# A change to a kernel

A Trainium2 kernel in raw Bass. Each change is traced through the code before it is run; then its result is given, and at the end why.

## The inputs

From the reference program:

~~~python
D_MODEL = 1024
BATCH = 1
SEQ = 256
DEPTH = 2
GRID_W = 64
CTX_LEN = 256
N_SUB = 3
D_FF = 2816
NA_HEADS = 8
NA_HEAD_DIM = 64
NA_KH = 8
NA_KW = 16
ML_HEADS = 4
ML_HEAD_DIM = 128
ML_CHUNK = 128
ROPE_THETA = 10000.0
SG_CHUNK = 128
SG_WIDTH = 2048
SG_GROUPS = 8
NA_WIDTH = NA_HEADS * NA_HEAD_DIM
ML_WIDTH = ML_HEADS * ML_HEAD_DIM
MIX_WIDTH = NA_WIDTH + ML_WIDTH
N_GATES = 4 * ML_HEADS
P_EVEN = 3 * NA_WIDTH + 4 * ML_WIDTH + N_GATES
SPLITS = (NA_WIDTH, 2 * NA_WIDTH, 3 * NA_WIDTH, 3 * NA_WIDTH + ML_WIDTH, 3 * NA_WIDTH + 2 * ML_WIDTH,
          3 * NA_WIDTH + 3 * ML_WIDTH, 3 * NA_WIDTH + 4 * ML_WIDTH)
N_EVEN = (DEPTH + 1) // 2
N_ODD = DEPTH // 2
EPS = 1e-6
HEAD_DIM = 64
BLOCK = 128
A_HEADS = 8
A_KV_HEADS = 2
WINDOW = 128
B_HEADS = 8
FOX_BIAS_INIT = 3.0
C_HEADS = 8
IDX_HEADS = 4
IDX_DIM = 64
DSA_TOPK_MAX = 256
D_HEADS = 8
MLA_Q_RANK = 256
MLA_KV_RANK = 128
MLA_NOPE = 64
MLA_ROPE = 32
MLA_V = 64
N_EXPERTS = 16
N_GROUPS = 4
TOPK_GROUPS = 1
def setup_inputs(seed=0):
    out = dict(first_inputs(seed))
    for name, value in second_inputs(seed + 1).items():
        if name != "x":
            out[name + "_2"] = value
    return out
def setup_inputs(seed=0):
    import zlib
    import numpy as np
    out = dict(_drawn_inputs(seed))
    spreads = {}
    factors = {'na_rpb': 8.0,
     'ml_head_g': 4.599,
     'sg_ln_g': 4.643,
     'sg_ln_b': 8.0,
     'even_b_f_2': 64.0,
     'even_sinks_2': 5.742,
     'odd_q_norm_2': 8.0,
     'odd_kv_norm_2': 8.0}
    for name, (base, spread) in spreads.items():
        noise = np.random.default_rng([zlib.crc32(name.encode()), seed]).standard_normal(out[name].shape)
        drawn = base * np.exp(spread * noise) if base else spread * noise
        out[name] = jnp.asarray(drawn.astype(out[name].dtype))
    for name, factor in factors.items():
        out[name] = (out[name] * factor).astype(out[name].dtype)
    return out
~~~

## The kernel

This version passes the check below. Parts that the changes do not touch are left out, as marked.

~~~python
from contextlib import ExitStack
import numpy as np
import concourse.bass as bass
from concourse import mybir
F32 = mybir.dt.float32
F32R = mybir.dt.float32r
ALU = mybir.AluOpType
ACT = mybir.ActivationFunctionType
AX = mybir.AxisListType
P = 128
D = 1024
KC = 8
T = 256
DFF = 2816
NF = 22
TILES = 16
SLAB = TILES * P
NR = 4
NB = 3
NM = 3
BIG = 1e30
ALPHA = float(4 ** 0.25)
class Queue:
    def __init__(self, sem, live):
        self.sem, self.n, self.live, self.waited = sem, 0, live, {}
        self.last = None
    def wait(self, *after):
        for tok in after:
            if tok is not None and self.waited.get(tok[0].name, 0) < tok[1]:
                self.waited[tok[0].name] = tok[1]
                if self.live is not None:
                    self.live.wait_ge(tok[0], tok[1])
    def op(self, fn, *after, inc=True):
        self.wait(*after)
        if self.live is not None:
            ins = fn(self.live)
            if inc:
                ins.then_inc(self.sem, 1)
        if not inc:
            return None
        self.n += 1
        self.last = (self.sem, self.n)
        return self.last
    def seq(self, fn, *after):
        return self.op(fn, self.last, *after)
    def dma(self, out, in_, slot, *after):
        self.wait(*after)
        if self.live is not None:
            self.live.dma_start(out, in_).then_inc(slot[0], 16)
        slot[1] += 16
        return (slot[0], slot[1])
class Memory:
    def __init__(self, nc, ctx):
        self.nc, self.ctx, self.found = nc, ctx, {}
    def sem(self, name):
        if name not in self.found:
            self.found[name] = self.ctx.enter_context(self.nc.semaphore(name))
        return self.found[name]
    def sbuf(self, name, shape, dt, where):
        if name not in self.found:
            self.found[name] = (where or self.ctx).enter_context(self.nc.sbuf_tensor(name, shape, dt))
        return self.found[name]
    def psum(self, name):
        if name not in self.found:
            self.found[name] = self.ctx.enter_context(self.nc.psum_tensor(name, [P, 512], F32))
        return self.found[name]
def walk(mem, dram, kinds, order, name=None, live=None):
    sem = mem.sem
    def sb(name, shape, dt=F32, where=None):
        return mem.sbuf(name, shape, dt, where)
    pe, act, dve, pool, sp = (Queue(sem("s_" + n), live if n == name else None)
                              for n in ("pe", "act", "dve", "pool", "sp"))
    V, A, pv, pa = dve.seq, act.seq, dve.op, act.op
    bank = [mem.psum(f"bank{i}") for i in range(8)]
    bank_free = [None] * 8
    turn = [0]
    def next_bank():
        b = turn[0] % 8
        turn[0] += 1
        return b
    raw = [sb(f"raw{i}", [P, SLAB]) for i in range(NR)]
    wh = [sb(f"wh{i}", [P, SLAB], F32R) for i in range(NB)]
    wl = [sb(f"wl{i}", [P, SLAB], F32R) for i in range(NB)]
    raw_slot = [[sem(f"s_raw{i}"), 0] for i in range(NR)]
    X = sb("X", [P, KC, 2 * T])
    hh = sb("hh", [P, KC, 2 * T], F32R)
    hl = sb("hl", [P, KC, 2 * T], F32R)
    MV = sb("MV", [P, 3, 72])
    GV = sb("GV", [P, 2, KC])
    HG = sb("HG", [P, 2, KC])
    sq = sb("sq", [P, 2, 512])
    rs = sb("rs", [P, 512])
    cslot = {}
    def const(name, shape, where=None, view=None, after=()):
        t = sb("c_" + name, shape, F32, where)
        cslot[name] = [sem("s_c_" + name), 0]
        tok = pool.dma(t[:], view if view is not None else dram[name], cslot[name], *after)
        return t, tok
    ident, t_ident = const("ident", [P, P])
    cvec, t_cvec = const("cvec", [P, KC, 2])
    bmod, t_bmod = const("bmod", [P, 2, 72])
    ng, t_ng = const("ng", [P, 7, KC])
    lng, t_lng = const("lng", [P, 8, KC])
    x_slot = [sem("s_x"), 0]
    t_x = pool.dma(X[:], dram["xT"], x_slot)
    ones = sb("ones", [P, P])
    t_ones = dve.op(lambda e: e.memset(ones[:], 1.0))
    landed, done, used = {}, {}, {}
    state = dict(fetched=0, split=0, tile=0, host=0)
    def fetch(upto):
        while state["fetched"] < min(upto, len(kinds)):
            i = state["fetched"]
            if i >= NR and i - NR not in done:
                return
            landed[i] = sp.dma(raw[i % NR][:], dram["wstream"][i], raw_slot[i % NR],
                               done[i - NR] if i >= NR else None)
            state["fetched"] += 1
    def split(upto):
        while state["split"] < min(upto, len(kinds)):
            i = state["split"]
            fetch(i + 1)
            if i not in landed:
                return
            if kinds[i] == "split":
                j = n_split[i]
                if j >= NB and split_of[j - NB] not in used:
                    return
                r, h, l = raw[i % NR], wh[j % NB], wl[j % NB]
                t = pa(lambda e: e.activation(h[:], r[:], ACT.Copy), landed[i], used[split_of[j - NB]] if j >= NB else None)
                done[i] = pv(lambda e: e.tensor_tensor(l[:], r[:], h[:].bitcast(F32), ALU.subtract), t)
            state["split"] += 1
            fetch(i + 1 + NR)
    split_of = [i for i, k in enumerate(kinds) if k == "split"]
    n_split = [kinds[:i].count("split") for i in range(len(kinds))]
    def tiles(names, kind="split"):
        i, at = divmod(state["tile"], TILES)
        if at == 0:
            order.append((kind, []))
        assert order[-1][0] == kind and at + len(names) <= TILES, (at, names)
        order[-1][1].extend(names)
        state["tile"] += len(names)
        split(i + NR)
        c = slice(at * P, (at + len(names)) * P)
        ends = at + len(names) == TILES
        if kind == "raw":
            return raw[i % NR][:, c], None, landed.get(i), ends, i
        j = n_split[i] % NB if kinds else 0
        return wh[j][:, c], wl[j][:, c], done.get(i), ends, i
    def pad():
        n = -state["tile"] % TILES
        if n:
            order[-1][1].extend([None] * n)
            i = state["tile"] // TILES
            state["tile"] += n
            used[i] = (pe.sem, pe.n)
    def mm(out, lhsT, rhs, start, stop, *after, inc=False):
        return pe.op(lambda e: e.matmul(out, lhsT, rhs, start=start, stop=stop, skip_group_check=True),
                     *after, inc=inc)
    def wmm(name, out, xh, xl, start, stop, *after):
        if state["tile"] % TILES == 0:
            more_mods(state["host"])
        h, l, tok, ends, i = tiles([name])
        mm(out, h, xh, start, False, tok, *after)
        mm(out, h, xl, False, False)
        t = mm(out, l, xh, False, stop, inc=ends or stop)
        if ends:
            used[i] = t
        return t
    def wmov(names, out, xh, xl, start, stop, *after):
        h, l, tok, ends, i = tiles(names)
        for j in range(len(out)):
            mm(out[j], xh[j], h, start, False, tok, *after)
            mm(out[j], xl[j], h, False, False)
            t = mm(out[j], xh[j], l, False, stop, inc=(ends or stop) and j == len(out) - 1)
        if ends:
            used[i] = t
        return t
    def to_parts(dst_h, dst_l, src, *after):
        t = pa(lambda e: e.activation(dst_h, src, ACT.Copy), *after)
        return pv(lambda e: e.tensor_tensor(dst_l, src, dst_h.bitcast(F32), ALU.subtract), t)
    def bc(ap, n):
        return ap.unsqueeze(1).to_broadcast([P, n, ap.shape[-1]])
    t_sc = pa(lambda e: e.activation(cvec[:], cvec[:], ACT.Silu), t_cvec)
    mod_tok = [None]
    early = ExitStack()
    macc = sb("macc", [P, 2, 2, D], F32, early)
    mring = sb("mring", [P, NM, D], F32, early)
    mods = [(l, term, k) for l in range(2) for term in range(9) for k in range(KC)]
    mod_slot = [[sem(f"s_mod{i}"), 0] for i in range(NM)]
    mod_sum, mod_landed, mod_at = [], [], [0]
    macc_read = [None, None]
    def mod_fetch(n, *after):
        if n < len(mods):
            l, term, k = mods[n]
            mod_landed.append(pool.dma(mring[:, n % NM, :], dram["wmod"][l, P * k:P * k + P, D * term:D * term + D],
                                       mod_slot[n % NM], *after))
    for n in range(NM):
        mod_fetch(n)
    def mod_block():
        n = mod_at[0]
        mod_at[0] += 1
        l, term, k = mods[n]
        a, src = term % 2, mring[:, n % NM, :]
        for who in range(2 if l == 0 and term < 6 else 1):
            acc, c = macc[:, a, who, :], cvec[:, k, who:who + 1]
            if k == 0:
                t = pv(lambda e: e.tensor_scalar(acc, src, c, None, ALU.mult), mod_landed[n], t_sc, macc_read[a])
            else:
                t = pv(lambda e: e.scalar_tensor_tensor(acc, src, c, acc, ALU.mult, ALU.add), mod_landed[n], dve_acc[who])
            dve_acc[who] = t
        mod_fetch(n + NM, t)
        if k == KC - 1:
            mod_sum.append((l, term, t))
    dve_acc = [None, None]
    def mod_sums():
        while mod_sum:
            l, term, t_acc = mod_sum.pop(0)
            a = term % 2
            for who in range(2 if l == 0 and term < 6 else 1):
                for half in range(2):
                    b = next_bank()
                    for m in range(4):
                        o = P * (4 * half + m)
                        t = mm(bank[b][:, P * m:P * m + P], macc[:, a, who, o:o + P], ones[:], True, True, t_acc, t_ones,
                               bank_free[b], inc=m == 3)
                    c = slice(KC * term + 4 * half, KC * term + 4 * half + 4)
                    bank_free[b] = mod_tok[0] = pv(lambda e: e.tensor_tensor(
                        MV[:, l if who == 0 else 2, c], bank[b][:, 0:512:P], bmod[:, l, c], ALU.add), t, t_bmod)
            macc_read[a] = t
    def more_mods(n):
        if n:
            mod_sums()
        for _ in range(min(n, len(mods) - mod_at[0])):
            mod_block()
    def mods_until(l, term):
        while mod_at[0] < 8 * (9 * l + term):
            more_mods(1)
        mod_sums()
    def mvec(w, term):
        return MV[:, w, KC * term:KC * term + KC]
    def at(t, k):
        return t[k] if isinstance(t, list) else t
    def ssq(n, t_in):
        b = next_bank()
        free = {}
        for k in range(KC):
            t = pa(lambda e: e.activation(sq[:, k % 2, 0:n], X[:, k, 0:n], ACT.Square), at(t_in, k), free.get(k - 2))
            free[k] = mm(bank[b][:, 0:n], ones[:], sq[:, k % 2, 0:n], k == 0, k == KC - 1, t, t_ones, bank_free[b],
                         inc=True)
        return b, free[KC - 1]
    def inv_root(b, n, scale, eps, t):
        t = V(lambda e: e.tensor_scalar(rs[:, 0:n], bank[b][:, 0:n], scale, eps, ALU.mult, ALU.add), t)
        bank_free[b] = t
        t = pa(lambda e: e.activation(rs[:, 0:n], rs[:, 0:n], ACT.Sqrt), t)
        return V(lambda e: e.reciprocal(rs[:, 0:n], rs[:, 0:n]), t)
    free_h = [None]
    def norm_mod(g, terms, n, t_in, tmp):
        for w, (row, _, s_scale) in enumerate(terms):
            t_gv = V(lambda e: e.scalar_tensor_tensor(GV[:, w, :], mvec(row, s_scale), 1.0, ng[:, g, :], ALU.add, ALU.mult),
                     t_ng, mod_tok[0], act.last)
        b, t = ssq(n, t_in)
        t_rs = inv_root(b, n, 1.0 / D, 1e-6, t)
        units = [(k, w) for k in range(KC) for w in range(len(terms))]
        t_part, t_h = {}, [None] * KC
        for u in range(len(units) + 1):
            if u < len(units):
                k, w = units[u]
                c = slice(T * w, T * w + T)
                row, s_shift, _ = terms[w]
                t = pv(lambda e: e.scalar_tensor_tensor(tmp[:, u % 4, :], X[:, k, c], GV[:, w, k:k + 1], rs[:, c],
                                                        ALU.mult, ALU.mult), t_rs, t_part.get(u - 4))
                t_part[u] = pa(lambda e: e.activation(hh[:, k, c], tmp[:, u % 4, :], ACT.Identity,
                                                      bias=mvec(row, s_shift)[:, k:k + 1]), t, free_h[0])
            if u:
                k, w = units[u - 1]
                c = slice(T * w, T * w + T)
                row, s_shift, _ = terms[w]
                t_h[k] = t_part[u - 1] = pv(lambda e: e.scalar_tensor_tensor(
                    hl[:, k, c], tmp[:, (u - 1) % 4, :], mvec(row, s_shift)[:, k:k + 1], hh[:, k, c].bitcast(F32),
                    ALU.add, ALU.subtract), t_part[u - 1])
        return t_h
    uid = [0]
    def ffn(l, j, t_in, terms, n):
        with ExitStack() as ph:
            uid[0] += 1
            u = uid[0]
            parts = [8, 7, 7] if n == 2 * T else [NF]
            with ExitStack() as pre:
                tmp = sb(f"tmp{u}", [P, 4, T], F32, pre)
                t_h = norm_mod(3 * l + (0 if j == 0 else 2), [(r, 3 * q, 3 * q + 1) for r, q in terms], n, t_in, tmp)
            H = sb(f"H{u}", [P, parts[0], n], F32R, ph)
            L = sb(f"L{u}", [P, parts[0], n], F32R, ph)
            s = sb(f"s{u}", [P, 2, n], F32, ph)
            f = sb(f"f{u}", [P, 2, n], F32, ph)
            sf, ff = {}, {}
            y_done = None
            x_done = [None] * KC
            for half, nf in enumerate(parts):
                ht = {}
                f0 = sum(parts[:half])
                for i in range(nf):
                    fi = f0 + i
                    ba, bb = next_bank(), next_bank()
                    for b, c0 in ((ba, 0), (bb, NF)):
                        for k in range(KC):
                            t = wmm(("fin", l, j, c0 + fi, k), bank[b][:, 0:n], hh[:, k, 0:n], hl[:, k, 0:n],
                                    k == 0, k == KC - 1, t_h[k], bank_free[b])
                    q = fi % 2
                    bank_free[ba] = ts = pa(lambda e, q=q, ba=ba: e.activation(s[:, q, :], bank[ba][:, 0:n], ACT.Silu),
                                            t, sf.get(fi - 2))
                    bank_free[bb] = sf[fi] = tf = pv(lambda e, q=q, bb=bb: e.tensor_tensor(
                        f[:, q, :], s[:, q, :], bank[bb][:, 0:n], ALU.mult), ts, t, ff.get(fi - 2))
                    ht[i] = ff[fi] = to_parts(H[:, i, :], L[:, i, :], f[:, q, :], tf, y_done)
                if half == 0:
                    mods_until(l, 6 * j + 3)
                    for w, (r, q) in enumerate(terms):
                        t_hg = V(lambda e: e.tensor_scalar(HG[:, w, :], mvec(r, 3 * q + 2), 0.5, None, ALU.mult), mod_tok[0])
                for d in range(KC):
                    b = next_bank()
                    for i in range(nf):
                        t = wmm(("fout", l, j, f0 + i, d), bank[b][:, 0:n], H[:, i, :], L[:, i, :],
                                i == 0, i == nf - 1, ht[i], bank_free[b])
                    y_done = t
                    for w in range(len(terms)):
                        c = slice(T * w, T * w + T)
                        t = pv(lambda e: e.scalar_tensor_tensor(
                            X[:, d, c], bank[b][:, c], HG[:, w, d:d + 1], X[:, d, c], ALU.mult, ALU.add), t, t_hg, x_done[d])
                    bank_free[b] = x_done[d] = t
            free_h[0] = y_done
        return x_done
    def attention(name, ph, heads, kinds_, host=None):
        nmax = P * max(kd[1](1) for kd in kinds_)
        E = sb(f"E_{name}", [P, 3, nmax], F32, ph)
        ET = sb(f"ET_{name}", [P, 2, nmax], F32, ph)
# ... lines 335 to 337 left out
        te, tt, tc, tp = {}, {}, {}, {}
        def first(u):
            (logits, keys, _, _, sinks, _), qb, h = units[u]
            n = P * keys(qb)
# ... lines 342 to 344 left out
            t = pv(lambda e: e.tensor_reduce(mx, bank[b][:, 0:n], AX.X, ALU.max), t)
            if sinks is None:
                t = pv(lambda e: e.tensor_scalar(nm, mx, -1.0, None, ALU.mult), t)
            else:
                t = pv(lambda e: e.tensor_scalar(nm, mx, sinks[0][:, h:h + 1], -1.0, ALU.max, ALU.mult), t, sinks[1])
            bank_free[b] = te[u] = pa(lambda e: e.activation(E[:, u % 3, 0:n], bank[b][:, 0:n], ACT.Exp, bias=nm, accum_out=sm),
                                      t, tt.get(u - 3))
        def second(u):
            (_, keys, _, _, _, _), qb, h = units[u]
            nk = keys(qb)
            b = 2 + u % 2
            for k in range(nk):
                tt[u] = pe.op(lambda e, k=k: e.transpose(bank[b][:, P * k:P * k + P], E[:, u % 3, P * k:P * k + P], ident[:]),
                              te[u], t_ident, bank_free[b], inc=k == nk - 1)
            bank_free[b] = tc[u] = pa(lambda e: e.activation(ET[:, u % 2, 0:P * nk], bank[b][:, 0:P * nk], ACT.Copy),
                                      tt[u], tp.get(u - 2))
        def third(u):
            (_, keys, values, out, sinks, t_v), qb, h = units[u]
# ... lines 363 to 367 left out
            if h == heads - 1:
                nm, sm, rc = (st[:, r, u + 1 - heads:u + 1] for r in (1, 2, 3))
                t = te[u]
                if sinks is not None:
                    t = pv(lambda e: e.tensor_tensor(rc, nm, sinks[0][:], ALU.add), t)
                    t = pa(lambda e: e.activation(rc, rc, ACT.Exp), t)
                    t = pv(lambda e: e.tensor_tensor(sm, sm, rc, ALU.add), t)
                t = pv(lambda e: e.reciprocal(rc, sm), t)
# ... lines 376 to 379 left out
        for u in range(len(units) + 3):
            if u < len(units):
                first(u)
            if 2 <= u < len(units) + 2:
                second(u - 2)
            if u >= 3:
                third(u - 3)
            if host is not None:
                host()
        return bank_free[5], tp[len(units) - 1]
    def turn_out(Y, t_y):
        t_h = []
        for c in range(KC):
            b = next_bank()
            for q in range(2):
                t = pe.op(lambda e, c=c, q=q, b=b: e.transpose(bank[b][:, P * q:P * q + P], Y[:, q, P * c:P * c + P], ident[:]),
                          t_y, t_ident, bank_free[b], inc=q == 1)
            bank_free[b] = t = to_parts(hh[:, c, 0:T], hl[:, c, 0:T], bank[b][:, 0:T], t, free_h[0])
            t_h.append(t)
        return t_h
    def project(name, chunks, c0, n, t_in, evac):
        for m in range(chunks):
            b = next_bank()
            for k in range(KC):
                t = wmm((name, c0 + m, k), bank[b][:, 0:n], hh[:, k, 0:n], hl[:, k, 0:n], k == 0, k == KC - 1, at(t_in, k),
                        bank_free[b])
            bank_free[b] = evac(m, bank[b], t)
        return t
    def project_tok(name, c0, ncol, blocks, t_in, evac):
        bs = [next_bank() for _ in range(blocks)]
        nt = ncol // P
        for k in range(KC):
            t = wmov([(name, c0 + m, k) for m in range(nt)], [bank[b][:, 0:ncol] for b in bs],
                     [hh[:, k, P * q:P * q + P] for q in range(blocks)],
                     [hl[:, k, P * q:P * q + P] for q in range(blocks)], k == 0, k == KC - 1, at(t_in, k),
                     *(bank_free[b] for b in bs))
        for q, b in enumerate(bs):
            bank_free[b] = evac(q, bank[b], t)
        return t
    def out_proj(name, t_h, evac, nk=KC, h=None, l=None):
        x_done = []
        for d in range(KC):
            b = next_bank()
            for k in range(nk):
                rh, rl = (hh[:, k, 0:T], hl[:, k, 0:T]) if h is None else (h[:, k, :], l[:, k, :])
                t = wmm((name, d, k), bank[b][:, 0:T], rh, rl, k == 0, k == nk - 1, at(t_h, k), bank_free[b])
            bank_free[b] = evac(d, bank[b], t)
            x_done.append(bank_free[b])
        free_h[0] = t
        return x_done
    mods_until(0, 2)
    state["host"] = 4
    t_X = ffn(0, 0, t_x, [(0, 0), (2, 0)], 2 * T)
    state["host"] = 0
    mods_until(1, 9)
    early.close()
    with ExitStack() as mx:
        Y = sb("Y", [P, 2, D], F32, mx)
        with ExitStack() as ph:
            tmp = sb("tmpm", [P, 4, T], F32, ph)
            t_h = norm_mod(1, [(0, 3, 4), (2, 3, 4)], 2 * T, t_X, tmp)
        t_ph = [act.last, dve.last]
        with ExitStack() as ph:
            qT = sb("qT", [P, 4, T], F32, ph)
            kT = sb("kT", [P, 4, 2 * T], F32, ph)
            vt = sb("vt", [P, 4, 512], F32, ph)
            bias = sb("bias", [P, 2, 2, T], F32, ph)
            nmask, t_nm = const("namask", [P, 2, T], ph, after=t_ph)
            bslot = [[sem(f"s_bias{i}"), 0] for i in range(2)]
            project("min", 4, 0, T, t_h, lambda m, b, t: V(lambda e: e.tensor_scalar(
                qT[:, m, :], b[:, 0:T], 0.125, None, ALU.mult), t))
            project("min", 4, 4, 2 * T, t_h, lambda m, b, t: V(lambda e: e.tensor_copy(kT[:, m, :], b[:]), t))
            project_tok("min", 8, 512, 4, t_h, lambda q, b, t: A(lambda e: e.activation(vt[:, q, :], b[:], ACT.Copy), t))
            t_qk, t_v = dve.last, act.last
            btok = {}
            def bias_load(u, *after):
                qb, h = divmod(u, 8)
                btok[u] = pool.dma(bias[:, 0, u % 2, :], dram["nabias"][:, h, qb, :], bslot[u % 2], *after)
            bias_load(0, *t_ph)
            bias_load(1, *t_ph)
            na_sum = {}
            def na_bias(u):
                na_sum[u] = pv(lambda e: e.tensor_tensor(bias[:, 1, u % 2, :], bias[:, 0, u % 2, :], nmask[:, u // 8, :], ALU.add),
                               btok[u], t_nm, na_sum.get(("read", u - 2)))
                if u + 2 < 16:
                    bias_load(u + 2, na_sum[u])
            def na_logits(h, qb, b):
                u = 8 * qb + h
                r = slice(64 * (h % 2), 64 * (h % 2) + 64)
                t = mm(bank[b][:], qT[r, h // 2, P * qb:P * qb + P], kT[r, h // 2, :], True, True, t_qk, bank_free[b],
                       inc=True)
                if u == 0:
                    na_bias(0)
                t = na_sum["read", u] = pv(lambda e: e.tensor_tensor(bank[b][:, 0:T], bank[b][:, 0:T], bias[:, 1, u % 2, :], ALU.add),
                                           t, na_sum[u])
                if u < 15:
                    na_bias(u + 1)
                return t
# ... lines 478 to 480 left out
        with ExitStack() as ph:
# ... lines 482 to 484 left out
            def kt(ch, h):
                o = T + P * (h % 2)
                return X[:, 2 * ch + h // 2, o:o + P]
# ... lines 488 to 492 left out
            mlm, t_mlm = const("mlmask", [P, 2, P], ph, after=t_ph)
            hg, t_hg = const("headg", [P, 512], ph, view=dram["headg"].partition_broadcast(P), after=t_ph)
            IR = sb("mIR", [4, 2, 512], F32, ph)
            FR = sb("mFR", [4, 2, 512], F32, ph)
            t1 = sb("mt1", [4, 2, 512], F32, ph)
            BR = sb("mBR", [4, 2, 512], F32, ph)
            MR = sb("mMR", [4, 2, 512], F32, ph)
            CR, AR, WR, ER = IR, FR, t1, BR
# ... lines 501 to 504 left out
            CC = sb("mCC", [P, 96], F32, ph)
            APB = sb("mAPB", [P, 2, 4, 4], F32, ph)
            CT = sb("mCT", [P, 8, 129], F32, ph)
            r1 = sq[:].rearrange("p a (b t) -> p (a b) t", b=2)
            W = sb("mW", [P, 3, P], F32, ph)
            SW = sb("mSW", [P, 3, P], F32, ph)
            QS = rs[:, 0:3 * P].rearrange("p (a b) -> p a b", b=P)
            KS = sb("mKS", [P, 3, P], F32, ph)
            dn = sb("mdn", [P, 4, 2], F32, ph)
            ss = sb("mss", [P, 3, 8], F32, ph)
            def gate_rows(b, t):
                for d in range(2):
                    A(lambda e, d=d: e.activation(IR[:, d, :], b[32 * d:32 * d + 4, :], ACT.Identity,
                                                  bias=gb[32 * d:32 * d + 4, :]), t, t_gb, *t_ph)
                    t2 = A(lambda e, d=d: e.activation(FR[:, d, :], b[64 + 32 * d:68 + 32 * d, :], ACT.Identity,
                                                       bias=gb[64 + 32 * d:68 + 32 * d, :]))
                return t2
# ... lines 522 to 530 left out
            def rotate(src, t_src):
                for hp in range(2):
                    b = next_bank()
                    t = mm(bank[b][:].rearrange("p (h t) -> p h t", h=2), swap[:], src[:, 2 * hp:2 * hp + 2, 0:T],
                           True, True, t_src, t_swap, bank_free[b], inc=True)
                    bank_free[b] = pv(lambda e: e.tensor_tensor(
                        r1[:, 2 * hp:2 * hp + 2, :], bank[b][:].rearrange("p (h t) -> p h t", h=2), bc(cs[:, 1, :], 2), ALU.mult),
                        t, t_cs, dve.last if hp == 0 else None)
                V(lambda e: e.tensor_tensor(src[:, :, 0:T], src[:, :, 0:T], bc(cs[:, 0, :], 4), ALU.mult))
                return V(lambda e: e.tensor_tensor(src[:, :, 0:T], src[:, :, 0:T], r1[:], ALU.add))
# ... lines 541 to 554 left out
                    def view(R, d=d, lo=lo, hi=hi):
                        return R[:, d, lo:hi] if d == 0 else R[:, d, lo:hi][:, ::-1]
                    def end(R, d=d, lo=lo, hi=hi):
                        return R[:, d, hi - 1:hi] if d == 0 else R[:, d, lo:lo + 1]
# ... lines 559 to 615 left out
            def scaled_keys(u):
                step, d, h = u
                ch = seqs[d][step]
                col = 12 * (4 * d + ch) + h
                n = len(k_tok)
                k_tok[u] = (n, pv(lambda e: e.tensor_scalar(KS[:, n % 3, :], kt(ch, h), CC[:, col + 4:col + 5], None, ALU.mult),
                                  t_kt, t_cc, k_read[n - 3] if n >= 3 else None))
            def outer(u):
                step, d, h = u
                n, t = k_tok[u]
                b = next_bank()
                t = mm(bank[b][:, 0:129], KS[:, n % 3, :], va[:, seqs[d][step], h, :], True, True, t, t_va, t_va1, bank_free[b], inc=True)
                k_read.append(t)
                return b, t
            def update(u, b, t):
                step, d, h = u
                x = 4 * d + h
                bank_free[b] = ct_tok[x] = pv(lambda e: e.scalar_tensor_tensor(
                    CT[:, x, :], CT[:, x, :], APB[:, d, step, h:h + 1], bank[b][:, 0:129], ALU.mult, ALU.add), t, t_ap,
                    ct_read[x], ct_tok[x])
# ... lines 636 to 662 left out
            def scores(i):
                b, j = sbank[i], i % 3
                bank_free[b] = t_sw[i] = pv(lambda e: e.tensor_tensor(SW[:, j, :], W[:, j, :], bank[b][:, 2 * P:3 * P], ALU.mult),
                                            t_exp[i], t_qs[i], num[i - 3][1] if i >= 3 else None)
            def numerator(i):
                step, d, h = units[i]
                ch, x, j = seqs[d][step], 4 * d + h, i % 3
                b = next_bank()
                mm(bank[b][:, 0:129], SW[:, j, :], va[:, ch, h, :], True, False, t_sw[i], t_va, t_va1, bank_free[b])
                t = ct_read[x] = mm(bank[b][:, 0:129], QS[:, j, :], CT[:, x, :], False, True, ct_tok[x], t_qs[i], inc=True)
                num[i] = (b, t)
                t_abs[i] = pa(lambda e: e.activation(dn[:, i % 4, 0:1], bank[b][:, 128:129], ACT.Abs), t, y_tok.get(i - 4))
                if step < 3:
                    out[units[i]] = outer(units[i])
# ... lines 677 to 716 left out
        t_X = out_proj("mout", t_h, lambda d, b, t: V(lambda e: e.scalar_tensor_tensor(
            X[:, d, 0:T], b[:, 0:T], mvec(0, 5)[:, d:d + 1], X[:, d, 0:T], ALU.mult, ALU.add), t))
    t_X = ffn(0, 1, t_X, [(0, 2)], T)
    t_X = ffn(1, 0, t_X, [(1, 0)], T)
    with ExitStack() as ph:
        tp = [act.last, dve.last, pe.last]
        tmp = sb("tmps", [P, KC, T], F32, ph)
# ... lines 724 to 730 left out
        t_h = norm_mod(4, [(1, 3, 4)], T, t_X, tmp)
# ... lines 732 to 765 left out
        t_X = out_proj("sgout", t_z, lambda d, b, t: V(lambda e: e.scalar_tensor_tensor(
            X[:, d, 0:T], b[:, 0:T], mvec(1, 5)[:, d:d + 1], X[:, d, 0:T], ALU.mult, ALU.add), t), 16, zh, zl)
    t_X = ffn(1, 1, t_X, [(1, 2)], T)
    def scaled_parts(g, bias, t_rs, parts):
        t_x, t_s, t_h = [], [], []
        for k in range(KC + 1):
# ... lines 772 to 784 left out
    t_X, t_h = scaled_parts(ng[:, 6, :], None, inv_root(b, T, 1.0 / D, 1e-6, t), True)
    def layer_norm(i, t_in, parts=False):
        b = next_bank()
        for k in range(KC):
            t = mm(bank[b][:, 0:T], ones[:], X[:, k, 0:T], k == 0, k == KC - 1, at(t_in, k), t_ones, bank_free[b], inc=k == KC - 1)
        bank_free[b] = t = V(lambda e: e.tensor_scalar(rs[:, T:2 * T], bank[b][:, 0:T], 1.0 / D, None, ALU.mult), t)
        t_c = [pv(lambda e: e.tensor_tensor(X[:, k, 0:T], X[:, k, 0:T], rs[:, T:2 * T], ALU.subtract), t) for k in range(KC)]
        b, t = ssq(T, t_c)
        return scaled_parts(lng[:, i, :], lng[:, 4 + i, :], inv_root(b, T, 1.0 / D, 1e-5, t), parts)
    def residual(d, b, t):
        return V(lambda e: e.scalar_tensor_tensor(X[:, d, 0:T], X[:, d, 0:T], ALPHA, b[:, 0:T], ALU.mult, ALU.add), t)
    queues = (pe, act, dve, pool, sp)
    def either(fn, flag, t_flag, tokens):
        for q in (pe, act, dve):
            q.wait(t_flag)
        def now():
            return ([(q.n, q.last, dict(q.waited)) for q in queues], list(bank_free), dict(state), dict(landed), dict(done),
                    dict(used), [x[1] for x in raw_slot], len(order), len(order[-1][1]), list(tokens))
        def back(was):
            for q, (n, last, waited) in zip(queues, was[0]):
                q.n, q.last, q.waited = n, last, dict(waited)
            bank_free[:], tokens[:] = was[1], was[9]
            for d, w in zip((state, landed, done, used), was[2:6]):
                d.clear()
                d.update(w)
            for x, value in zip(raw_slot, was[6]):
                x[1] = value
            del order[was[7]:]
            del order[-1][1][was[8]:]
# ... lines 814 to 832 left out
    def moe(l, t_in):
        with ExitStack() as ph:
# ... lines 835 to 839 left out
            R = [sb(f"R{l}_{i}", [P, 2, 16], F32, ph) for i in range(6)]
# ... lines 841 to 850 left out
            XG = sb(f"XG{l}", [P, KC, T], F32, ph)
            YG = sb(f"YG{l}", [P, 2, D], F32, ph)
            PT = sb(f"PT{l}", [P, 2 * T], F32, ph)
            gG = sb(f"gG{l}", [4, T], F32, ph)
            gB = sb(f"gB{l}", [P, 2, T], F32, ph)
            H = sb(f"mH{l}", [P, 8, T], F32, ph)
# ... lines 857 to 875 left out
            V(lambda e: e.tensor_reduce(gs[:, 0, :], pr[:], AX.X, ALU.max))
            def pick(src, dst, n, tmp):
                V(lambda e: e.tensor_reduce(sm[:, 0, :], src, AX.X, ALU.max))
                V(lambda e: e.tensor_tensor(tmp, src, sm[:, 0, :].unsqueeze(2).to_broadcast([P, 2, n]), ALU.is_equal))
                V(lambda e: e.tensor_tensor(tmp, tmp, bc(first[:, 0:n], 2), ALU.mult), t_first)
                V(lambda e: e.tensor_reduce(sm[:, 1, :], tmp, AX.X, ALU.max))
                V(lambda e: e.tensor_tensor(dst, tmp, sm[:, 1, :].unsqueeze(2).to_broadcast([P, 2, n]), ALU.is_equal))
# ... lines 883 to 885 left out
            def g16(i):
                return gs[:, i, :].unsqueeze(2).to_broadcast([P, 8, 4])
# ... lines 888 to 914 left out
            def group(g, n):
                S = n // P
                turn4 = [0]
                def small_bank():
                    turn4[0] += 1
                    return turn4[0] % 4
# ... lines 921 to 1005 left out
    def scope_end():
        return [act.last, dve.last, pe.last]
    with ExitStack() as mx:
        tp = scope_end()
        Y = sb("Y2", [P, 2, D], F32, mx)
# ... lines 1011 to 1024 left out
        def scaled(dst):
            return lambda m, b, t: V(lambda e: e.tensor_scalar(dst[:, m, :], b[:, 0:T], 0.125, None, ALU.mult), t, *tp)
# ... lines 1027 to 1049 left out
        bank_free[b] = t_cc = V(lambda e, b=b: e.tensor_copy(cc[:], bank[b][:, 0:16].rearrange("p (q h) -> p q h", q=2)), t)
        def sw_logits(h, qb, b):
            n = P * (qb + 1)
            r = slice(64 * (h // 4), 64 * (h // 4) + 64)
            t = mm(bank[b][:, 0:n], qa[r, h % 4, P * qb:P * qb + P], ka[r, 0:n], True, True, t_qk, bank_free[b], inc=True)
            slope = -float(np.float32(2.0) ** np.float32(-(h + 1)))
            return pv(lambda e: e.scalar_tensor_tensor(bank[b][:, 0:n], swm[:, qb, 0:n], slope, bank[b][:, 0:n], ALU.mult, ALU.add),
                      t, t_swm)
        def fo_logits(h, qb, b):
            n = P * (qb + 1)
            r = slice(64 * (h % 2), 64 * (h % 2) + 64)
            mm(bank[b][:, 0:n], qb_[r, h // 2, P * qb:P * qb + P], kb_[r, h // 2, 0:n], True, False, t_qk, bank_free[b])
            t = mm(bank[b][:, 0:n], s8[:, h, :], fr[:, 2, 0:n], False, True, t_cum, t_s8, inc=True)
            return pv(lambda e: e.scalar_tensor_tensor(bank[b][:, 0:n], bank[b][:, 0:n], cc[:, qb, h:h + 1], cam[:, qb, 0:n],
                                                       ALU.add, ALU.add), t, t_cam, t_cc)
# ... lines 1065 to 1070 left out
        t_h = turn_out(Y, t)
        t_X = out_proj("wo0", t_h, residual)
    t_X, _ = layer_norm(0, t_X)
    t_X = moe(0, t_X)
    t_X, t_h = layer_norm(1, t_X, True)
    with ExitStack() as mx:
        tp = scope_end()
        Y = sb("Y3", [P, 2, D], F32, mx)
# ... lines 1079 to 1106 left out
        rt = sb("o_rt", [P, 2, T], F32, mx)
        def selection(t_in):
            V(lambda e: e.memset(onT[:], 1.0), *tp)
            t_rl = {}
# ... lines 1111 to 1149 left out
        def pump(n):
            for _ in range(n):
                next(steps[0], None)
        def taken(dst, scale=None, n=0):
            def evac(m, b, t):
                t = pa(lambda e: e.activation(dst(m), b[:, 0:T], ACT.Copy, scale=scale or 1.0), t, *tp)
                if n:
                    pump(n)
                return t
            return evac
# ... lines 1160 to 1162 left out
        def vw_evac(q, b, t):
            V(lambda e: e.tensor_copy(vw[:, q, :], b[:, 0:P]), t, *tp)
            return V(lambda e: e.tensor_scalar(wi[:, q, :], vw[:, q, 64:68], 0.5, None, ALU.mult))
# ... lines 1166 to 1173 left out
        t_sq = [pa(lambda e: e.activation(lsq[:, k, :], cq[:, k, :], ACT.Square), t_cq, *tp) for k in range(3)]
# ... lines 1175 to 1183 left out
        bank_free[b] = t_ms
        t = pa(lambda e: e.activation(rs[:], rs[:], ACT.Sqrt), t_ms)
        project("oin", 2, 2, T, t_h, taken(lambda m: qc[:, 2 + m, :], 0.125, 1))
        t_rs = pv(lambda e: e.reciprocal(rs[:], rs[:]), t)
# ... lines 1188 to 1197 left out
        def rotate(src, t_src):
            n = src.shape[1]
            b = next_bank()
            o = bank[b][:, 0:n * T].rearrange("p (h t) -> p h t", h=n)
            t = mm(o, osw[:], src, True, True, t_src, t_osw, bank_free[b], inc=True)
            bank_free[b] = V(lambda e: e.tensor_tensor(rt[r, 0:n, :], o[r], ocs[r, 1, :].unsqueeze(1).to_broadcast([32, n, T]), ALU.mult), t, t_ocs)
            V(lambda e: e.tensor_tensor(src[r], src[r], ocs[r, 0, :].unsqueeze(1).to_broadcast([32, n, T]), ALU.mult))
            return V(lambda e: e.tensor_tensor(src[r], src[r], rt[r, 0:n, :], ALU.add))
# ... lines 1206 to 1232 left out
            def la_logits(h, qb, b):
                n = P * (qb + 1)
                t = mm(bank[b][:, 0:n], qf[0:96, h, P * qb:P * qb + P], kf[0:96, h, 0:n], True, True, t_r, bank_free[b], inc=True)
                return pv(lambda e: e.tensor_tensor(bank[b][:, 0:n], bank[b][:, 0:n], cam[:, qb, 0:n], ALU.add), t, t_cam)
            def ds_logits(h, qb, b):
                if not t_dd:
                    pump(100)
                    t_dd[0] = dve.last
                n = P * (qb + 1)
                rr = slice(64 * (h % 2), 64 * (h % 2) + 64)
                t = mm(bank[b][:, 0:n], qc[rr, h // 2, P * qb:P * qb + P], kc_[rr, 0:n], True, True, t_qk, bank_free[b], inc=True)
                slope = -float(np.float32(2.0) ** np.float32(-(h + 1)))
                return pv(lambda e: e.scalar_tensor_tensor(bank[b][:, 0:n], dd[:, qb, 0:n], slope, bank[b][:, 0:n],
                                                           ALU.mult, ALU.add), t, t_dd[0])
# ... lines 1247 to 1250 left out
        t_h = turn_out(Y, t)
        t_X = out_proj("wo1", t_h, residual)
    t_X, _ = layer_norm(2, t_X)
    t_X = moe(1, t_X)
    t_X, _ = layer_norm(3, t_X)
    o_slot = [sem("s_out"), 0]
    t_o = sp.dma(dram["out"], X[:, :, 0:T], o_slot, t_X[KC - 1])
    sp.wait(t_o, *((slot[0], slot[1]) for slot in cslot.values()))
    assert state["tile"] % TILES == 0, state
def program(nc, dram):
    order = []
    with ExitStack() as ctx:
# ... lines 1263 to 1265 left out
        dram["wstream"] = nc.dram_tensor("in_wstream", (len(order), P, SLAB), F32, kind="ExternalInput").ap()
        block = ctx.enter_context(nc.Block())
        @block.sync
        def _(e):
            walk(mem, dram, kinds, [], "sp", e)
        @block.gpsimd
        def _(e):
            walk(mem, dram, kinds, [], "pool", e)
        @block.scalar
        def _(e):
            walk(mem, dram, kinds, [], "act", e)
        @block.vector
        def _(e):
            walk(mem, dram, kinds, [], "dve", e)
        @block.tensor
        def _(e):
            walk(mem, dram, kinds, [], "pe", e)
# ... lines 1283 to 1326 left out
    def blocks(a):
        return np.ascontiguousarray(a.astype(f).reshape(2, P, T).transpose(1, 0, 2))
# ... lines 1329 to 1339 left out
def chunk(v, n):
    return np.ascontiguousarray(v.reshape(n, P).T)
# ... lines 1342 to 1371 left out
def stream(a, order):
    def cols(w, parts):
        out = []
        for p in parts:
            out.append(np.zeros((w.shape[0], p), np.float32) if isinstance(p, int) else w[:, p[0]:p[1]])
        return np.concatenate(out, 1)
# ... lines 1378 to 1395 left out
    ukvv = cols(ukv, [(128 * h + 64, 128 * h + 128) for h in range(8)])
    def tile(name):
        n = name[0]
        if n in two or n == "sgin":
# ... lines 1400 to 1421 left out
def kernel(**inputs):
# ... lines 1423 to 1427 left out
    dram = {n: nc.dram_tensor("in_" + n, v.shape, F32, kind="ExternalInput").ap() for n, v in arrays.items()}
    dram["out"] = nc.dram_tensor("out_0", (P, KC, T), F32, kind="ExternalOutput").ap()
# ... lines 1430 to 1435 left out
~~~

## The check

Each version is built for the chip and then run in the instruction-level simulator with its race detector on. The run must end, and the outputs must be finite and agree with the reference within bounds. A version can fail by a data race, a semaphore race, a deadlock, NaN or inf, wrong values, a read of memory that it has not written, or a refusal by the build. The simulator fills memory that was never written with NaN and refuses most reads of bytes that still belong to an earlier tile.

## Change 1, to the kernel above

~~~diff
--- before.py
+++ after.py
@@ -96,24 +96,23 @@
         cslot[name] = [sem("s_c_" + name), 0]
         tok = pool.dma(t[:], view if view is not None else dram[name], cslot[name], *after)
         return t, tok
+    cvec, t_cvec = const("cvec", [P, KC, 2])
     ident, t_ident = const("ident", [P, P])
-    cvec, t_cvec = const("cvec", [P, KC, 2])
     bmod, t_bmod = const("bmod", [P, 2, 72])
     ng, t_ng = const("ng", [P, 7, KC])
     lng, t_lng = const("lng", [P, 8, KC])
-    x_slot = [sem("s_x"), 0]
-    t_x = pool.dma(X[:], dram["xT"], x_slot)
     ones = sb("ones", [P, P])
     t_ones = dve.op(lambda e: e.memset(ones[:], 1.0))
     landed, done, used = {}, {}, {}
     state = dict(fetched=0, split=0, tile=0, host=0)
+    raw_free = [()] * NR
     def fetch(upto):
         while state["fetched"] < min(upto, len(kinds)):
             i = state["fetched"]
             if i >= NR and i - NR not in done:
                 return
             landed[i] = sp.dma(raw[i % NR][:], dram["wstream"][i], raw_slot[i % NR],
-                               done[i - NR] if i >= NR else None)
+                               *((done[i - NR],) if i >= NR else raw_free[i]))
             state["fetched"] += 1
     def split(upto):
         while state["split"] < min(upto, len(kinds)):
@@ -157,9 +156,10 @@
         return pe.op(lambda e: e.matmul(out, lhsT, rhs, start=start, stop=stop, skip_group_check=True),
                      *after, inc=inc)
     def wmm(name, out, xh, xl, start, stop, *after):
-        if state["tile"] % TILES == 0:
+        starts = state["tile"] % TILES == 0
+        h, l, tok, ends, i = tiles([name])
+        if starts:
             more_mods(state["host"])
-        h, l, tok, ends, i = tiles([name])
         mm(out, h, xh, start, False, tok, *after)
         mm(out, h, xl, False, False)
         t = mm(out, l, xh, False, stop, inc=ends or stop)
@@ -187,15 +187,13 @@
     mring = sb("mring", [P, NM, D], F32, early)
     mods = [(l, term, k) for l in range(2) for term in range(9) for k in range(KC)]
     mod_slot = [[sem(f"s_mod{i}"), 0] for i in range(NM)]
-    mod_sum, mod_landed, mod_at = [], [], [0]
+    mod_sum, mod_landed, mod_at = [], {}, [2 * KC]
     macc_read = [None, None]
     def mod_fetch(n, *after):
         if n < len(mods):
             l, term, k = mods[n]
-            mod_landed.append(pool.dma(mring[:, n % NM, :], dram["wmod"][l, P * k:P * k + P, D * term:D * term + D],
-                                       mod_slot[n % NM], *after))
-    for n in range(NM):
-        mod_fetch(n)
+            mod_landed[n] = pool.dma(mring[:, n % NM, :], dram["wmod"][l, P * k:P * k + P, D * term:D * term + D],
+                                     mod_slot[n % NM], *after)
     def mod_block():
         n = mod_at[0]
         mod_at[0] += 1
@@ -253,22 +251,64 @@
         bank_free[b] = t
         t = pa(lambda e: e.activation(rs[:, 0:n], rs[:, 0:n], ACT.Sqrt), t)
         return V(lambda e: e.reciprocal(rs[:, 0:n], rs[:, 0:n]), t)
+    def first_mods():
+        rows = [next_bank(), next_bank()]
+        for k in range(KC):
+            r = raw[k % NR]
+            t_w = sp.dma(r[:], dram["wmod"][0, P * k:P * k + P, 0:2 * D], raw_slot[k % NR], *raw_free[k % NR])
+            if k == 3:
+                t_x = sp.dma(X[:], dram["xT"], [sem("s_x"), 0])
+            for half, b in enumerate(rows):
+                t_row = mm(bank[b][0:2, :], cvec[:, k, :], r[:, 512 * half:512 * half + 512], k == 0, k == KC - 1, t_w, t_sc,
+                           inc=half == 1)
+            for who in range(2):
+                acc, c = macc[:, 1, who, :], cvec[:, k, who:who + 1]
+                if k == 0:
+                    t = pv(lambda e: e.tensor_scalar(acc, r[:, D:2 * D], c, None, ALU.mult), t_w, t_sc)
+                else:
+                    t = pv(lambda e: e.scalar_tensor_tensor(acc, r[:, D:2 * D], c, acc, ALU.mult, ALU.add), t_w, dve_acc[who])
+                dve_acc[who] = t
+            raw_free[k % NR] = (t_row, t)
+            if k == 5:
+                b_sq, t_sq = ssq(2 * T, t_x)
+            if k == 6:
+                t_rs = inv_root(b_sq, 2 * T, 1.0 / D, 1e-6, t_sq)
+        for n in range(NM):
+            mod_fetch(2 * KC + n, t_w)
+        fetch(NR)
+        mod_sum.append((0, 1, t))
+        for half, b in enumerate(rows):
+            bank_free[b] = t = pa(lambda e: e.activation(macc[0:2, 0, 0, 512 * half:512 * half + 512], bank[b][0:2, :], ACT.Copy), t_row)
+        b = next_bank()
+        for m in range(KC):
+            t_row = pe.op(lambda e: e.transpose(bank[b][:, 2 * m:2 * m + 2], macc[0:2, 0, 0, P * m:P * m + P], ident[0:2, 0:2]),
+                          t, t_ident, bank_free[b], inc=m == KC - 1)
+        macc_read[0] = t_row
+        for who in range(2):
+            bank_free[b] = pv(lambda e: e.tensor_tensor(MV[:, 2 * who, 0:KC], bank[b][:, who:2 * KC:2], bmod[:, 0, 0:KC], ALU.add),
+                              t_row, t_bmod)
+        mod_sums()
+        return t_x, t_rs
     free_h = [None]
-    def norm_mod(g, terms, n, t_in, tmp):
+    def norm_mod(g, terms, n, t_in, tmp, t_rs=None):
+        first = t_rs is not None
         for w, (row, _, s_scale) in enumerate(terms):
             t_gv = V(lambda e: e.scalar_tensor_tensor(GV[:, w, :], mvec(row, s_scale), 1.0, ng[:, g, :], ALU.add, ALU.mult),
                      t_ng, mod_tok[0], act.last)
-        b, t = ssq(n, t_in)
-        t_rs = inv_root(b, n, 1.0 / D, 1e-6, t)
+        if not first:
+            b, t = ssq(n, t_in)
+            t_rs = inv_root(b, n, 1.0 / D, 1e-6, t)
         units = [(k, w) for k in range(KC) for w in range(len(terms))]
         t_part, t_h = {}, [None] * KC
         for u in range(len(units) + 1):
+            if first and u == 10:
+                split(2)
             if u < len(units):
                 k, w = units[u]
                 c = slice(T * w, T * w + T)
                 row, s_shift, _ = terms[w]
                 t = pv(lambda e: e.scalar_tensor_tensor(tmp[:, u % 4, :], X[:, k, c], GV[:, w, k:k + 1], rs[:, c],
-                                                        ALU.mult, ALU.mult), t_rs, t_part.get(u - 4))
+                                                        ALU.mult, ALU.mult), t_rs, t_gv, t_part.get(u - 4))
                 t_part[u] = pa(lambda e: e.activation(hh[:, k, c], tmp[:, u % 4, :], ACT.Identity,
                                                       bias=mvec(row, s_shift)[:, k:k + 1]), t, free_h[0])
             if u:
@@ -280,14 +320,14 @@
                     ALU.add, ALU.subtract), t_part[u - 1])
         return t_h
     uid = [0]
-    def ffn(l, j, t_in, terms, n):
+    def ffn(l, j, t_in, terms, n, t_rs=None):
         with ExitStack() as ph:
             uid[0] += 1
             u = uid[0]
             parts = [8, 7, 7] if n == 2 * T else [NF]
             with ExitStack() as pre:
                 tmp = sb(f"tmp{u}", [P, 4, T], F32, pre)
-                t_h = norm_mod(3 * l + (0 if j == 0 else 2), [(r, 3 * q, 3 * q + 1) for r, q in terms], n, t_in, tmp)
+                t_h = norm_mod(3 * l + (0 if j == 0 else 2), [(r, 3 * q, 3 * q + 1) for r, q in terms], n, t_in, tmp, t_rs)
             H = sb(f"H{u}", [P, parts[0], n], F32R, ph)
             L = sb(f"L{u}", [P, parts[0], n], F32R, ph)
             s = sb(f"s{u}", [P, 2, n], F32, ph)
@@ -427,9 +467,9 @@
             x_done.append(bank_free[b])
         free_h[0] = t
         return x_done
-    mods_until(0, 2)
+    t_X, t_rs = first_mods()
     state["host"] = 4
-    t_X = ffn(0, 0, t_x, [(0, 0), (2, 0)], 2 * T)
+    t_X = ffn(0, 0, t_X, [(0, 0), (2, 0)], 2 * T, t_rs)
     state["host"] = 0
     mods_until(1, 9)
     early.close()
~~~

### Trace

1. The diff, in order.
 - Constants: `cvec` is loaded before `ident`. The pool load of `X` is removed. `raw_free = [()] * NR` is new.
 - `fetch`: a first-use slab waits on `raw_free[i]`.
 - `wmm`: `tiles` runs before `more_mods`.
 - Modulation ring: `mod_landed` becomes a dict, `mod_at` starts at 16, and the three opening fetches go.
 - `first_mods`: new. It uses raw0..3, `X`, banks 0..7, `macc`, `MV`, `sq` and `rs`.
 - `norm_mod`: optional `t_rs`, a `split(2)` at u == 10, and `t_gv` added to a wait.
 - `ffn`: passes `t_rs`. The driver calls `first_mods` in place of `mods_until(0, 2)`.

2. Constant order and `X`. `t_sc` still waits `t_cvec`. `X` is now written by `sp.dma(X[:], dram["xT"], [sem("s_x"), 0])`, so its token is (s_x, 16). Who waits on it? `ssq(2 * T, t_x)` passes a tuple, `at` returns it whole, and ScalarE waits s_x >= 16 before the first Square. PE waits on each Square, and DVE waits on PE's last sum in `inv_root`. The later DVE reads of `X` wait `t_rs`, so they lie behind the load. It closes by that chain.

3. Raw slots, by hand. k=0..3: raw0..3, no wait, each semaphore to 16. The `X` load follows raw3 on the queue. k=4: raw0 waits `raw_free[0] = (t_row, t)` from k=0, then 32. k=7: raw3 to 32. Do the tokens cover every reader? `t_row` comes from the half 1 matmul, and matmuls complete in program order. `t` is DVE's who=1 op, behind who=0 on a strict FIFO. Both readers waited `t_w`. Two DMAs of one semaphore are therefore never in flight together.

4. `fetch(NR)` after the loop: slabs 0..3 wait the k=4..7 pairs and raise the semaphores to 48, so `landed[0] = (s_raw0, 48)`. Pool's `mod_fetch(16 + n, t_w)` waits s_raw3 >= 32. Can the third DMA supply part of that 32? It is issued only after PE and DVE consumed k=7, which itself required 32. No. Slab 4 is fetched only when `done[0]` exists, as the early return demands. In the recording walk `kinds` looks to be empty and the fetch loop then does nothing; the call is left out.

5. Row matmuls. lhsT `cvec[:, k, :]` is [128, 2] and rhs is [128, 512], giving [2, 512] in one bank, all F32, for halves 0 and 1 of D=1024. Banks 0 and 1 hold separate groups, started at k=0 and stopped at k=7. Does `ssq` at k=5 clear one of them? It takes bank 2, and the zero region of a start flag is one bank by the Trainium skill's PSUM page. The groups survive. PE waits `t_w` and `t_sc`.

6. Accumulator for term 1. `acc = macc[:, 1, who, :]` takes columns D:2D, a 1024-wide match. k=0 is a multiply; k=1..7 wait `dve_acc[who]`, so the same-engine read after write has its semaphore. `inv_root` at k=6 only inserts two DVE ops and a ScalarE Sqrt between them, with their own waits. `mod_sum.append((0, 1, t))` takes `t` of k=7, before that name is reassigned. The PE sums wait it.

7. Row evacuation. ScalarE copies banks 0 and 1 into `macc[0:2, 0, 0, ...]` after the last `t_row`, and these bytes have no earlier user. Is only half the row waited for by the transposes? `t` is the second copy's token, and ScalarE is in order, so both halves are in. Bank 3 receives eight [128, 2] F32 transposes at columns 2m, with identity [2, 2] matching the two input partitions. A start flag in each clears bits, not data, so the earlier pairs remain. The last one gives `t_row` and `macc_read[0]`.

8. Layout in `MV`. Bank 3 column 2m+who at partition p holds row who, column 128m+p. `who:2*KC:2` yields eight columns for m=0..7, and `MV[:, 2 * who, 0:KC]` is row 0 or 2, as `l if who == 0 else 2` gives for l=0. The bias slice is `bmod[:, 0, 0:KC]`. Every partition and column is written once. One PSUM input per DVE op is legal.

9. Are the term 0 values visible to readers? `mod_sums` uses banks 4..7 and sets `mod_tok[0]` to a later DVE token. The `GV` op waits it, which covers both term 0 writes. ScalarE's bias read waits the `tmp` write, later again on DVE. The DVE `hl` op follows the same wait. Closed.

10. Block numbering. n=16 is (0, 2, 0); its `macc` half is 0, and its k=0 op waits `macc_read[0]`, the transposes. Slots: 16, 17, 18 map to 1, 2, 0, each first load 16. Block 16 then fetches 19 into slot 1 after its last reader. Term 3 starts at 24 with half 1 and waits `macc_read[1]`. The last block is 143; further fetches stop at `n < len(mods)`. `mods_until(0, 3)` reaches 24, which supplies the term 2 that `HG` reads.

11. The swap in `wmm`. Could `tiles` first make a cycle? Every token is made before its waiter in the one walk that all engines share, so the waits remain acyclic. Does `mod_sums` hit the open bank? At fi=0, `ba`, `bb` are 0, 1 and the turn stands at 2. A sum takes at most four banks, say 2..5, leaving `ba` and `bb` alone. One slab start falls in each 16 products, so at most one sum runs per pair. In `fout`, with 7 or 8 products per bank, at most one falls inside an open bank. The bank-free token evaluated before the call is for the untouched bank.

12. `norm_mod` with `first`. At u=10, `split(2)` casts slabs 0 and 1 on ScalarE after s_raw0 and s_raw1 reach 48, and DVE subtracts after the casts. `wh[0..1]` have no earlier readers. Slabs 4 and 5 are then fetched behind `done[0]` and `done[1]`. With `inv_root` now before `GV`, `t_rs` no longer covers the `GV` write. Is `GV` then read stale? The added `t_gv`, the last of the two writes, sits in the wait of the `tmp` op. Closed there.

13. `rs` and `sq`. `rs` is written at k=6 and nothing rewrites it until the next norm; `sq` reuse waits `free.get(k - 2)`. Banks 0..3 are reused only through `bank_free`, all set. PE reuse of bank 2 waits DVE's `rs` op.

14. Aliasing on `early.close()`. All modulation blocks and sums precede it, as `mods_until(1, 9)` demands; the new two-row write in `macc` was read by PE long before. Allocation sizes do not grow.

15. Weighing. No step reached a fault. The riskiest access is the `GV` pointer-scalar read after the reordered `inv_root`, closed by `t_gv`; next is the raw slot reuse, closed by `raw_free[i]`. The forecast is that the run ends with agreeing values, with small doubt left for unseen lines.

Verdict before the run: it passes the check (chance of passing: 91 in 100).

### Result

The version passed the check.

## Why change 1 passed

A near version failed with a data race:

~~~text
RaceCondition: Single-core race (core 0)
READ(GV) without proper synchronization with prior op WRITE(GV) which is DVE instruction #27, but this READ is only synchronized with DVE instructions through #26.
Prior Instruction I-4607 : DVE TensorScalarPtr wait:S[s_dve]>=26 out=[dt.float32@GV_set+8:[[16, 128], [1, 8]]] in=[dt.float32@MV_set+152:[[216, 128], [1, 8]], 1, dt.float32@c_ng_set:[[56, 128], [1, 8]]] op0=AluOpType.add reverse0=False op1=AluOpType.mult reverse1=False apply_transpose=False is_tensor_scalar_addr=False is_scalar_tensor_tensor=True is_tensor_tensor_scan=False negate_second_output=False  update:S[s_dve]++1
[cut]
~~~

From that version to this one:

~~~diff
--- before.py
+++ after.py
@@ -309,5 +309,5 @@
                 row, s_shift, _ = terms[w]
                 t = pv(lambda e: e.scalar_tensor_tensor(tmp[:, u % 4, :], X[:, k, c], GV[:, w, k:k + 1], rs[:, c],
-                                                        ALU.mult, ALU.mult), t_rs, t_part.get(u - 4))
+                                                        ALU.mult, ALU.mult), t_rs, t_gv, t_part.get(u - 4))
                 t_part[u] = pa(lambda e: e.activation(hh[:, k, c], tmp[:, u % 4, :], ACT.Identity,
                                                       bias=mvec(row, s_shift)[:, k:k + 1]), t, free_h[0])
~~~

The change moves `inv_root` into `first_mods`, ahead of the two `GV` writes in `norm_mod`. In the kernel before the change `inv_root` came after them. Its `V` ops waited on `dve.last`, so `t_rs` also covered `GV`. After the change `t_rs` is older than both writes, and only the added `t_gv` in the wait of the `tmp` op orders the first pointer-scalar read of w=1, `GV[:, w, k:k + 1]` at u=1.

The near version lacks exactly that token. Its message fits the count of DVE ops: 1 memset, 16 accumulations, 2 in `inv_root`, 2 for the row term of `MV`, and 4 in `mod_sums` make 25. `GV` w=0 is then #26 and w=1 is #27. Op #27 waits `s_dve` >= 26, so a reader behind it is covered only through #26. The printed part does not name the reader; likely it is the `tmp` op at u=1, the first to read w=1.

The rule comes from the message and agrees with the Trainium skill's VectorE page: program order on the engine does not make a read after write safe, and a semaphore wait does. `t_gv` is the token of the w=1 write, which itself waited on w=0, so one wait covers both. What the near version would do on a chip is not run.

The trace in hindsight. The forecast was right. Step 12 decided it: it asked whether `GV` is read unordered once `inv_root` runs earlier, and closed that with `t_gv`. The near version's race confirms the line is needed.

Step 10 is false in "`mods_until(0, 3)` reaches 24". Half 0 of the first `ffn` makes 8 × 16 = 128 products, which is 8 slab starts with 4 blocks each, so `mod_at` is already 16 + 32 = 48. The loop there makes no trip and only `mod_sums()` runs.

Step 4 partly rested on the left-out recording walk. The pass settles, for the simulator, the doubts over raw slot reuse and the bank turns.

To carry over. When a computation is hoisted above writes that its completion token used to cover, check every reader that waited only on that token, including reads on the same VectorE queue, and find the token that now orders each write.
